# A change to a kernel

A Trainium2 kernel in raw Bass. Each change is traced through the code before it is run; then its result is given, and at the end why.

## The inputs

From the reference program:

~~~python
D_MODEL = 1024
BATCH = 1
SEQ = 256
DEPTH = 2
N_MIXERS = 4
N_MEM = 256
EPS = 1e-6
NEG = -1e30
D_FF = ((8 * D_MODEL // 3 + 255) // 256) * 256
POOL_WINDOWS = (2, 4, 8, 16)
POOL_GROUP = D_MODEL // len(POOL_WINDOWS)
NSA_HEADS = 16
NSA_KV_HEADS = 4
NSA_HEAD_DIM = D_MODEL // NSA_HEADS
NSA_CMP_BLOCK = 32
NSA_CMP_STRIDE = 16
NSA_SEL_BLOCK = 64
NSA_N_SELECT = 16
NSA_WINDOW = 512
NSA_CMP_HIDDEN = 4 * NSA_HEAD_DIM
NSA_Q_BLOCK = 64
NSA_KV_WIDTH = NSA_KV_HEADS * NSA_HEAD_DIM
NSA_FORCE = 1e4
NSA_IN_WIDTH = D_MODEL + 6 * NSA_KV_WIDTH + 3 * NSA_HEADS
GLA_HEADS = 4
GLA_DK = D_MODEL // 2 // GLA_HEADS
GLA_DV = D_MODEL // GLA_HEADS
GLA_GATE_RANK = 16
GLA_TAU = 16.0
GLA_CHUNK = 64
GLA_IN_WIDTH = 2 * GLA_HEADS * GLA_DK + 2 * GLA_HEADS * GLA_DV + GLA_GATE_RANK
CONV_WIDTH = 31
XATTN_HEADS = 4
XATTN_HEAD_DIM = D_MODEL // XATTN_HEADS
F32 = jnp.float32
DEPTH_2 = 1
HEAD_DIM = 64
DIFF_HEADS = 4
DIFF_V_DIM = 2 * HEAD_DIM
DSA_HEADS = 4
DSA_LATENT = 128
def setup_inputs(seed=0):
    out = dict(first_inputs(seed))
    for name, value in second_inputs(seed + 1).items():
        if name != "x":
            out[name + "_2"] = value
    return out
def setup_inputs(seed=0):
    import zlib
    import numpy as np
    out = dict(_drawn_inputs(seed))
    spreads = {}
    factors = {'ffn1_norm': 3.989,
     'mix_norm': 3.039,
     'xattn_norm': 8.0,
     'mem_norm': 8.0,
     'ffn2_norm': 5.268,
     'pool_b': 2.711,
     'norm_mix_2': 4.531,
     'gate_b_2': 8.0,
     'diff_lambda_2': 6.101,
     'diff_subln_2': 8.0,
     'dsa_kv_norm_2': 8.0,
     'norm_mlp_2': 3.582}
    for name, (base, spread) in spreads.items():
        noise = np.random.default_rng([zlib.crc32(name.encode()), seed]).standard_normal(out[name].shape)
        drawn = base * np.exp(spread * noise) if base else spread * noise
        out[name] = __import__('jax').numpy.asarray(drawn.astype(out[name].dtype))
    for name, factor in factors.items():
        out[name] = (out[name] * factor).astype(out[name].dtype)
    return out
~~~

## The kernel

This version passes the check below. Parts that the changes do not touch are left out, as marked.

~~~python
import math
from contextlib import ExitStack
import numpy as np
import concourse.bass as bass
from concourse import mybir
F32 = mybir.dt.float32
F32R = mybir.dt.float32r
ALU = mybir.AluOpType
ACT = mybir.ActivationFunctionType
AX = mybir.AxisListType.X
P = 128
D = 1024
S = 256
T = S // P
KD = D // P
# ... lines 16 to 18 left out
NEG = -1e30
BIG = 3.0e38
# ... lines 21 to 24 left out
COLS = dict(aq=0, ak=512, av=1024, bq=1536, bkv=2048, biq=2176, bik=2432, biw=2464,
            cq=2472, ck=2728, cv=2984, g=3240)
N_BUCKETS, MAX_DISTANCE = 32, 128
TOPK = 64
LAM_INIT = 0.8 - 0.6 * math.exp(-0.3 * 0)
POOL_WINDOWS = (2, 4, 8, 16)
C_IDENT, C_FLIP, C_CAUSAL, C_CMP, C_VIS = 0, 128, 256, 512, 544
C_HOT, C_BAND, C_END = 546, 930, 930 + 4 * 384
# ... lines 33 to 64 left out
    def next(self, slot):
        self.n[slot] += 1
        return self.n[slot]
# ... lines 68 to 70 left out
    def next(self, k=1):
        self.n += k
        return self.n
def build(nc, A, out, upto=None):
    ds = bass.ds
    with ExitStack() as ctx:
        def sb(name, shape, dt=F32):
            return ctx.enter_context(nc.sbuf_tensor(name, shape, dt))
        def sem(name):
            return ctx.enter_context(nc.semaphore(name))
# ... lines 81 to 91 left out
        cst = sb("cst", [P, C_HOT])
# ... lines 93 to 95 left out
        ps = ctx.enter_context(nc.psum_tensor("ps", [P, 8, 512], F32))
# ... lines 97 to 100 left out
        landed = [sem(f"landed{s}") for s in range(SLOTS)]
        hi_ready = [sem(f"hi_ready{s}") for s in range(SLOTS)]
        lo_ready = [sem(f"lo_ready{s}") for s in range(SLOTS)]
        consumed = [sem(f"consumed{s}") for s in range(SLOTS)]
        stage_act, stage_dve = sem("stage_act"), sem("stage_dve")
        x_half = sem("x_half")
        x_in, mem_in, const_in, gain_in = sem("x_in"), sem("mem_in"), sem("const_in"), [sem(f"gain_in{b}") for b in range(2)]
        zero_made, mix_in = sem("zero_made"), sem("mix_in")
        squared, rstd_made, rows_normed = sem("squared"), sem("rstd_made"), sem("rows_normed")
        rows_turned, aT_hi_made, aT_made = sem("rows_turned"), sem("aT_hi_made"), sem("aT_made")
        pool_step, act_step, dve_step = sem("pool_step"), sem("act_step"), sem("dve_step")
        act_evac, dve_evac = sem("act_evac"), sem("dve_evac")
        gate_half, silu_made, hid_made = sem("gate_half"), sem("silu_made"), sem("hid_made")
        hid_turned, hT_hi_made, hT_made = sem("hid_turned"), sem("hT_hi_made"), sem("hT_made")
        scored, maxed, exped, weighed = sem("scored"), sem("maxed"), sem("exped"), sem("weighed")
        probs_turned, probs_kept, pv_done = sem("probs_turned"), sem("probs_kept"), sem("pv_done")
        o_hi, o_kept = sem("o_hi"), sem("o_kept")
        cmp_scored, cmp_centred, cmp_exped, cmp_weighed = (sem(f"cmp_{n}") for n in ("scored", "centred", "exped", "weighed"))
        cmp_turned, cmp_kept = sem("cmp_turned"), sem("cmp_kept")
        pos_in, pos_made, w2_in, gelu_made, cmp_made = (sem(n) for n in ("pos_in", "pos_made", "w2_in", "gelu_made", "cmp_made"))
        cond_in, cond_made = sem("cond_in"), sem("cond_made")
        ada_landed, ada_used, ada_out = ([sem(f"{n}{b}") for b in range(2)] for n in ("ada_landed", "ada_used", "ada_out"))
        ada_in, ada_summed, ones_made = sem("ada_in"), sem("ada_summed"), sem("ones_made")
        hot_in, dist_made, dist_out, skew_in = (sem(n) for n in ("hot_in", "dist_made", "dist_out", "skew_in"))
# ... lines 125 to 131 stand in the diff
        PT = area[:, 6144:8192]
# ... lines 133 to 137 left out
        Pb = [xnf[:, 512 * b:512 * b + 512] for b in range(3)]
# ... lines 139 to 156 left out
        yT = area[:, 0:2048].rearrange("p (k s) -> p k s", k=KD)
# ... lines 158 to 160 left out
        bgate = area[:, 3072:9216].rearrange("p (t n) -> p t n", t=T)
        aqT = area[:, 9216:10240].rearrange("p (k s) -> p k s", k=4)
        akT = area[:, 10240:11264].rearrange("p (k s) -> p k s", k=4)
        av = area[:, 11264:12288].rearrange("p (t n) -> p t n", t=T)
        bqT = area[:, 9216:10240].rearrange("p (k s) -> p k s", k=4)
        kvn = area[:, 10240:10496].rearrange("p (t n) -> p t n", t=T)
        iqT = area[:, 10496:11008].rearrange("p (k s) -> p k s", k=2)
        ikT = area[:, 11008:11264]
        cqT = area[:, 11264:11776].rearrange("p (k s) -> p k s", k=2)
        ckT = area[:, 11776:12288].rearrange("p (k s) -> p k s", k=2)
        cv = area[:, 12288:12800].rearrange("p (t n) -> p t n", t=T)
        iw = area[:, 12800:12816].rearrange("p (t n) -> p t n", t=T)
        bias = area[:, 12816:13840].rearrange("p (h k) -> p h k", h=4)
# ... lines 174 to 176 left out
        PTd = hsf.rearrange("p (h m q) -> p h m q", h=4, m=2)
# ... lines 178 to 184 stand in the diff
        condT = area[:, 13952:13960]
# ... lines 186 to 209 left out
        def program(e):
# ... lines 211 to 238 left out
                    return e.cut()
# ... lines 240 to 252 stand in the diff
            e.merge()
# ... lines 254 to 256 left out
            e.ada(1)
# ... lines 258 to 262 left out
        def _(sp):
            uses = Uses()
            stages = Count()
            def slab(slot, halves, n=None):
# ... lines 267 to 270 left out
                for dst, src in halves:
                    sp.dma_start(dst, src).then_inc(landed[slot], 16)
            def pieces(w, cols, n, pair):
                wv = w.rearrange("(k p) n -> p k n", p=P)
                for s in range(2):
                    d = raw[:, pair + s, 0:4 * n].rearrange("p (k n) -> p k n", k=4)
                    slab(pair + s, [(d[:, :, to:to + m], wv[:, 4 * s:4 * s + 4, c:c + m]) for to, c, m in cols])
            def chunk(w, c0, n, pair):
                wv = w.rearrange("(k p) n -> p k n", p=P)
                for s in range(2):
                    d = raw[:, pair + s, 0:4 * n].rearrange("p (k n) -> p k n", k=4)
                    slab(pair + s, [(d[:, 2 * j:2 * j + 2, :],
                                     wv[:, 4 * s + 2 * j:4 * s + 2 * j + 2, c0:c0 + n]) for j in range(2)])
# ... lines 284 to 298 left out
            class Sp:
# ... lines 300 to 370 left out
                def nsa_attend(self):
                    stages.next()
                    chunk(A["nsa_w_o"][0], 0, 512, 0)
# ... lines 374 to 397 stand in the diff
                    for s in range(2):
# ... lines 399 to 404 left out
                def mlp(self):
# ... lines 406 to 409 left out
                    base = list(uses.n)
# ... lines 411 to 441 left out
        def _(pool):
            stages, steps = Count(), Count()
            squares = Count()
            def enter():
                if stages.n:
                    pool.wait_ge(stage_act, stages.n)
                    pool.wait_ge(stage_dve, stages.n)
                stages.next()
# ... lines 450 to 469 left out
            class Pool:
# ... lines 471 to 524 left out
                def ada(self, part):
                    enter()
                    pool.memset(ones, 1.0).then_inc(ones_made, 1)
                    pool.wait_ge(ones_made, part + 1)
# ... lines 529 to 543 stand in the diff
                    load_skew(1)
                def diff_norm(self):
# ... lines 546 to 553 left out
                def latent(self):
                    enter()
# ... lines 556 to 563 stand in the diff
                    enter()
                    enter()
# ... lines 566 to 576 left out
            pool.wait_ge(pool_step, steps.next())
            pool.memset(minus_half, -0.5).then_inc(pool_step, 1)
            pool.memset(zero.bitcast(F32)[:, :], 0.0).then_inc(zero_made, 1)
            pool.wait_ge(pool_step, steps.next())
            program(Pool())
        @block.scalar
        def _(act):
            stages, steps, uses, done = Count(), Count(), Uses(), Uses()
            c_sq, c_norm, c_turned, c_ffn, c_turn = Count(), Count(), Count(), Count(), Count()
            units, groups = Count(), Count()
            def enter(updates_x=False):
                if stages.n:
                    act.wait_ge(stage_dve, stages.n)
                    act.wait_ge(stage_act, stages.n)
                stages.next()
                fresh[0] = updates_x
                x_updates.next(int(updates_x))
            fresh, x_updates = [False], Count()
            def leave():
                act.drain().then_inc(stage_act, 1)
            arrived = [0] * SLOTS
            def split(slot, n=None, doubled=False, transfers=2):
                if n is None:
                    n = uses.next(slot)
                if type(n) is int:
                    arrived[slot] += 16 * transfers
                    act.wait_ge(landed[slot], arrived[slot])
                else:
                    act.wait_ge(landed[slot], 32 * n + (arrived[slot] - 32 * uses.n[slot]))
                if not (type(n) is int and n == 1):
# ... lines 607 to 613 stand in the diff
                    if c + 1 < count:
                        for s in range(2):
                            split(2 * ((c + 1) % 2) + s, doubled=c + 1 in doubled,
                                  transfers=dict(transfers).get(c + 1, 2))
                    pair = 2 * (c % 2)
                    done.next(pair)
# ... lines 620 to 625 stand in the diff
                    split(s)
            def turned(banks):
                for b in range(banks):
                    act.wait_ge(rows_turned, c_turned.next())
                    t, k = b // 2, 4 * (b % 2)
                    act.activation(aT_hi[:, k:k + 4, t * P:(t + 1) * P],
                                   ps[:, b, :].rearrange("p (k n) -> p k n", k=4), ACT.Copy).then_inc(aT_hi_made, 1)
            class Act:
# ... lines 634 to 663 left out
                    def evac(c, b):
                        if c < 2:
                            return act.activation(kT[:, 4 * c:4 * c + 2, :], ps[:, b, :], ACT.Copy)
                        return act.activation(vm[:, 0, 512 * (c - 2):512 * (c - 1)], ps[:, b, :], ACT.Copy)
# ... lines 668 to 753 left out
                    def evac(c, b):
                        if c < 2:
                            return act.activation(qT[:, 4 * c:4 * c + 2, :], ps[:, b, :], ACT.Copy, scale=0.125)
                        if c < 4:
                            return act.drain()
                        if c < 6:
                            return act.activation((ksT, kwT)[c - 4][:, 0:2, :], ps[:, b, :], ACT.Copy)
                        if c == 6:
                            return act.activation(area[:, 8192:9216].rearrange("p (v t n) -> p t v n", v=2, t=2)[:, 0],
                                                  ps[:, b, :].rearrange("p (v n) -> p v n", v=2), ACT.Copy)
                        return act.activation(gates[:, :, :], ps[:, b, 0:96].rearrange("p (t n) -> p t n", t=2),
                                              ACT.Sigmoid)
# ... lines 766 to 827 left out
                def ada(self, part):
                    enter()
                    if part == 0:
                        act.wait_ge(dist_made, 1)
                        act.activation(dist_rows, ps[0:12, 6, 0:384], ACT.Copy).then_inc(dist_made, 1)
# ... lines 833 to 857 stand in the diff
                def exps(self, u, segs, U):
                    b = 2 * (u % 2)
                    act.wait_ge(maxed, U + 1)
                    for j, (c, n) in enumerate(segs):
                        last = act.activation(Pb[u % 2][:, c:c + n], Pb[u % 2][:, c:c + n], ACT.Exp, scale=-1.0,
                                              bias=nmx[:, b + j:b + j + 1], accum_out=den[:, b + j:b + j + 1])
                    last.then_inc(exped, 1)
                def diff(self):
# ... lines 866 to 869 left out
                    def keep(u):
# ... lines 871 to 874 left out
                        act.activation(PTu[u % 2][:, 0:w], ps[:, 4 + u % 2, 0:w], ACT.Copy).then_inc(probs_kept, 1)
                    def out(u):
                        act.wait_ge(pv_done, groups.n + u + 1)
                        act.activation(oA[:, u % 2, u // 2, :], ps[:, 6 + u % 2, 0:P], ACT.Copy).then_inc(o_hi, 1)
# ... lines 879 to 889 left out
                def diff_norm(self):
                    enter()
                    act.wait_ge(branch_done, 1)
                    act.activation(yT[:, 0:2, :], ps[:, 0, :], ACT.Copy)
                    leave()
                def sparse_inputs(self):
                    enter()
                    def evac(c, b):
# ... lines 898 to 910 stand in the diff
                def latent(self):
# ... lines 912 to 926 stand in the diff
                    w = P * (t + 1)
                    def keep(u):
                        act.wait_ge(probs_turned, units.n + u + 1)
                        act.activation(PTd[:, u, 0:t + 1, :], ps[:, 2 + u % 2, 0:w].rearrange("p (m q) -> p m q", q=P), ACT.Copy)\
# ... lines 931 to 937 left out
                    act.activation(o_lat, ps[:, 4, :], ACT.Copy).then_inc(lat_kept, 1)
# ... lines 939 to 1010 left out
        def _(dve):
            stages, steps, uses, done = Count(), Count(), Uses(), Uses()
            c_norm, c_turned, c_ffn, c_turn = Count(), Count(), Count(), Count()
            units, groups, chunk_no = Count(), Count(), Count()
            def enter():
                if stages.n:
                    dve.wait_ge(stage_dve, stages.n)
                    dve.wait_ge(stage_act, stages.n)
                stages.next()
            def leave():
                dve.drain().then_inc(stage_dve, 1)
            def step(ins):
                ins.then_inc(dve_step, 1)
                dve.wait_ge(dve_step, steps.next())
            def split(slot, n=None, doubled=False):
# ... lines 1026 to 1028 left out
                if doubled:
                    hi, of = twice(slot)
                    lo = wlo[:, slot, :].rearrange("p (g a n) -> p g a n", a=2, n=64)
# ... lines 1032 to 1038 stand in the diff
                    if c + 1 < count:
                        for s in range(2):
                            split(2 * ((c + 1) % 2) + s, doubled=c + 1 in doubled)
                    pair = 2 * (c % 2)
                    done.next(pair)
# ... lines 1044 to 1049 stand in the diff
            def lower(b, dst_hi, dst_lo, src):
                dve.wait_ge(aT_hi_made, c_turned.next())
                dve.tensor_tensor(dst_lo, src, dst_hi, ALU.subtract).then_inc(aT_made, 1)
            def ada_slab(turn, n):
                cs, buf = ada_turns[turn]
# ... lines 1055 to 1072 left out
            class Dve:
# ... lines 1074 to 1099 left out
                    def evac(c, b):
                        if c < 2:
                            return dve.tensor_copy(kT[:, 4 * c + 2:4 * c + 4, :], ps[:, b + 1, :])
                        return dve.tensor_copy(vm[:, 1, 512 * (c - 2):512 * (c - 1)], ps[:, b + 1, :])
# ... lines 1104 to 1172 left out
                    def weigh(u):
                        b = 2 * (u % 3)
                        dve.wait_ge(exped, units.n + u + 1)
                        step(dve.reciprocal(rec[:, b:b + 1], den[:, b:b + 1]))
                        dve.tensor_scalar(Pb[u % 3][:, 0:S], Pb[u % 3][:, 0:S], rec[:, b:b + 1], None, ALU.mult)\
                           .then_inc(weighed, 1)
# ... lines 1179 to 1202 left out
                    def evac(c, b):
                        for t in range(T):
                            at = x[:, t, 512 * c:512 * c + 512]
                            if gated:
                                y = hs[:, t, :]
                                step(dve.tensor_tensor(y, ps[:, b + t, :], out_gate[:, 512 * c:512 * c + 512], ALU.mult))
                                last = dve.tensor_tensor(at, at, y, ALU.add)
                            else:
                                last = dve.tensor_tensor(at, at, ps[:, b + t, :], ALU.add)
                            if t == 0 and c == 1:
                                last.then_inc(x_half, 1)
                        return last
# ... lines 1215 to 1269 left out
                    def weigh(u):
                        t, b = u // 4 % 2, 2 * (u % 3)
                        w, h = P * (t + 1), 4 * (u // 8) + u % 4
                        dve.wait_ge(exped, units.n + u + 1)
                        step(dve.reciprocal(rec[:, b:b + 2], den[:, b:b + 2]))
                        for j in range(2):
                            p = Pb[u % 3][:, w * j:w * j + w]
                            last = dve.tensor_scalar(p, p, rec[:, b + j:b + j + 1], gates[:, t, 3 * h + 1 + j:3 * h + 2 + j],
                                                     ALU.mult, ALU.mult)
                        last.then_inc(weighed, 1)
# ... lines 1280 to 1313 left out
                def ada(self, part):
                    enter()
                    if part == 0:
# ... lines 1317 to 1322 left out
                        step(dve.tensor_tensor(neg_lam, lam2[:, 1:2], lam2[:, 0:1], ALU.subtract))
                        step(dve.tensor_scalar(neg_lam, neg_lam, -LAM_INIT, None, ALU.add))
                    for c in range(6):
# ... lines 1326 to 1353 stand in the diff
                    dve.tensor_scalar(subln, subln, 1.0 - LAM_INIT, None, ALU.mult)
                    leave()
                def diff(self):
# ... lines 1357 to 1368 left out
                    def weigh(u):
                        b, w = 2 * (u % 2), P * (u % 2 + 1)
                        p0, p1 = Pb[u % 2][:, 0:w], Pb[u % 2][:, w:2 * w]
                        dve.wait_ge(exped, units.n + u + 1)
                        step(dve.reciprocal(rec[:, b:b + 2], den[:, b:b + 2]))
                        step(dve.tensor_tensor(rec[:, b + 1:b + 2], rec[:, b + 1:b + 2], neg_lam, ALU.mult))
                        step(dve.tensor_scalar(p1, p1, rec[:, b + 1:b + 2], None, ALU.mult))
                        dve.scalar_tensor_tensor(out=p0, in0=p0, scalar=rec[:, b:b + 1], in1=p1, op0=ALU.mult, op1=ALU.add)\
                           .then_inc(weighed, 1)
# ... lines 1378 to 1385 left out
                def diff_norm(self):
# ... lines 1387 to 1389 left out
                    dve.tensor_reduce(ss8, sq.rearrange("p (u e) -> p u e", u=8), AX.X, ALU.add).then_inc(summed, 1)
# ... lines 1391 to 1393 left out
                    dve.tensor_tensor(o8, o8, subln.unsqueeze(1).to_broadcast([P, 8, P]), ALU.mult).then_inc(branch_kept, 1)
                    dve.wait_ge(branch_done, 1)
                    dve.tensor_copy(yT[:, 2:4, :], ps[:, 1, :].rearrange("p (k n) -> p k n", k=2))
                    leave()
                def sparse_inputs(self):
# ... lines 1399 to 1413 stand in the diff
                def latent(self):
# ... lines 1415 to 1417 left out
                    for t in range(T):
                        last = dve.scalar_tensor_tensor(out=kvn[:, t, :], in0=kvn[:, t, :], scalar=rstd8[:, t:t + 1],
                                                        in1=kv_gain, op0=ALU.mult, op1=ALU.mult)
                    last.then_inc(branch_kept, 1)
                    dve.wait_ge(branch_kept, 3)
                    dve.tensor_copy(kvT, ps[:, 0, 0:S])
                    leave()
                def select(self):
                    enter()
                    base = steps.n
                    at = [0]
                    def each(make):
                        for t in range(T):
                            if at[0] >= T:
                                dve.wait_ge(dve_step, base + at[0] - 1)
                            make(t, P * (t + 1)).then_inc(dve_step, 1)
                            at[0] += 1
                    dve.wait_ge(index_scored, 2)
                    for h in (0, 4, 1, 5, 2, 6, 3, 7):
                        if h < 4:
                            dve.wait_ge(relu_made, h + 1)
                        def weigh(t, w):
                            src = ps[:, 4 * t + h % 4, w * (h // 4):w * (h // 4) + w]
                            wk = work[t]
                            if h == 0:
                                return dve.tensor_scalar(wk, src, iw[:, t, h:h + 1], None, ALU.mult)
                            return dve.scalar_tensor_tensor(out=wk, in0=src, scalar=iw[:, t, h:h + 1], in1=wk,
                                                            op0=ALU.mult, op1=ALU.add)
                        each(weigh)
                    each(lambda t, w: dve.tensor_tensor(work[t], work[t], cst[:, C_CAUSAL + S - w:C_CAUSAL + S], ALU.add))
                    for _ in range(TOPK // 8):
                        each(lambda t, w: dve.max(top8[t], work[t]))
                        each(lambda t, w: dve.match_replace(work[t], top8[t], work[t], -BIG))
                    each(lambda t, w: dve.tensor_scalar(sel[t], work[t], -2.0e38, NEG, ALU.is_gt, ALU.mult))
                    steps.next(at[0])
                    leave()
                def dsa(self, t):
                    enter()
                    w = P * (t + 1)
# ... lines 1457 to 1465 stand in the diff
                    top(0)
# ... lines 1467 to 1569 left out
        def _(pe):
# ... lines 1571 to 1573 left out
            def enter():
                if stages.n:
                    pe.wait_ge(stage_act, stages.n)
                    pe.wait_ge(stage_dve, stages.n)
                stages.next()
# ... lines 1579 to 1605 left out
            def rows(b):
                return [("N", t, 0, 512, ps[:, b + t, :]) for t in range(T)]
            def turned(b):
                return [("T", 128 * j, 128, ps[:, b + j // 2, 256 * (j % 2):256 * (j % 2) + 256]) for j in range(4)]
            def bank():
                return 4 * (chunk_no.n % 2)
# ... lines 1612 to 1620 left out
            class Pe:
# ... lines 1622 to 1848 left out
                def ada(self, part):
# ... lines 1850 to 1853 left out
                        pe.matmul(ps[0:12, 6, 0:384], rel, hot, start=True, stop=True).then_inc(dist_made, 1)
                    pe.wait_ge(ones_made, part + 1)
# ... lines 1856 to 1865 stand in the diff
                    for j in range(2):
# ... lines 1867 to 1876 stand in the diff
                    pe.wait_ge(weighed, U + 1)
                    if u >= 2:
                        pe.wait_ge(probs_kept, U - 1)
                    for m in range(t + 1):
                        last = pe.transpose(ps[:, b, P * m:P * m + P], Pb[u % 2][:, P * m:P * m + P], ident)
                    last.then_inc(probs_turned, 1)
                def diff(self):
# ... lines 1884 to 1912 left out
                def diff_norm(self):
                    enter()
                    pe.wait_ge(branch_kept, 1)
                    for h in range(4):
                        for t in range(T):
                            c = S * (h % 2) + P * t
                            last = pe.transpose(ps[:, h // 2, c:c + P], oA[:, t, h, :], ident)
                    last.then_inc(branch_done, 1)
                def sparse_inputs(self):
# ... lines 1922 to 1933 stand in the diff
                    pe.wait_ge(branch_kept, 2)
# ... lines 1935 to 1950 stand in the diff
                    def score(u):
                        if u >= 2:
                            pe.wait_ge(maxed, units.n + u - 1)
                        pe.matmul(ps[:, u % 2, 0:w], bqT[:, u, t * P:(t + 1) * P], kvT[:, 0:w], start=True, stop=True)\
# ... lines 1955 to 2086 left out
    A = {n: nc.dram_tensor(f"in_{n}", a.shape, F32, kind="ExternalInput").ap() for n, a in arrays.items()}
# ... lines 2088 to 2091 left out
~~~

## The check

Each version is built for the chip and then run in the instruction-level simulator with its race detector on. The run must end, and the outputs must be finite and agree with the reference within bounds. A version can fail by a data race, a semaphore race, a deadlock, NaN or inf, wrong values, a read of memory that it has not written, or a refusal by the build. The simulator fills memory that was never written with NaN and refuses most reads of bytes that still belong to an earlier tile.

## Change 1, to the kernel above

~~~diff
--- before.py
+++ after.py
@@ -125,7 +125,7 @@
         lam_summed, row_in, gate_b_in, bias_turned = (sem(n) for n in ("lam_summed", "row_in", "gate_b_in", "bias_turned"))
         summed, powered, index_scored, lat_kept = (sem(n) for n in ("summed", "powered", "index_scored", "lat_kept"))
         branch_done, branch_kept, mask_row = sem("branch_done"), sem("branch_kept"), sem("mask_row")
-        stored, relu_made = sem("stored"), sem("relu_made")
+        stored, relu_made, index_read = sem("stored"), sem("relu_made"), sem("index_read")
         kT = area[:, 0:2048].rearrange("p (k s) -> p k s", k=KD)
         vm = area[:, 2048:4096].rearrange("p (t d) -> p t d", t=T)
         qT = area[:, 4096:6144].rearrange("p (k s) -> p k s", k=KD)
@@ -178,7 +178,8 @@
         skew = gain[:, 1, :].rearrange("p (h k) -> p h k", h=4)
         PTu = [xnf[:, 1056 + 256 * b:1312 + 256 * b] for b in range(2)]
         o_lat, score_part = xnf[:, 1056:1568], xnf[:, 1568:1824]
-        sel = [Pb[1][:, 256:384], Pb[0][:, 256:512]]
+        sel = [yT[:, 4:5 + t, P * t:P * t + P] for t in range(T)]
+        index_bank = (2, 3, 6, 7)
         work = [xnf[:, 1056:1184], xnf[:, 1184:1440]]
         top8 = [xnf[:, 1824:1832], xnf[:, 1960:1968]]
         subln, kv_gain = xnf[:, 1568:1696], xnf[:, 1832:1960]
@@ -240,13 +241,12 @@
             e.norm(10, turn=False, keep=True)
             e.ada(0)
             e.norm(11, modulate=True)
-            e.gate_inputs()
-            e.diff_inputs()
+            e.wide_inputs()
+            e.diff_bias()
             e.diff()
             e.diff_norm()
             e.sparse_inputs()
             e.latent()
-            e.select()
             e.dsa(0)
             e.dsa(1)
             e.moba()
@@ -374,24 +374,25 @@
                     ada_slabs(1)
                 def skip(self, *_):
                     stages.next()
-                ada = diff = diff_norm = latent = select = dsa = skip
+                ada = diff_bias = diff = diff_norm = latent = dsa = skip
                 def moba(self):
                     stages.next(2)
-                def gate_inputs(self):
+                def wide_inputs(self):
                     stages.next()
-                    for c in range(6):
-                        chunk(A["w_in_2"][0], COLS["g"] + 512 * c, 512, 2 * (c % 2))
-                def diff_inputs(self):
-                    stages.next(2)
-                    for c, n in enumerate(("aq", "ak", "av")):
-                        chunk(A["w_in_2"][0], COLS[n], 512, 2 * (c % 2))
+                    w = A["w_in_2"][0]
+                    chunk(w, COLS["g"], 512, 0)
+                    pieces(w, [(0, COLS["biq"], 256)] + [(256 + 32 * j, COLS["bik"], 32) for j in range(4)]
+                           + [(384, COLS["biw"], 8)], 392, 2)
+                    for c in range(1, 6):
+                        chunk(w, COLS["g"] + 512 * c, 512, 2 * ((c + 1) % 2))
+                    for c, n in enumerate(("aq", "ak", "av"), 7):
+                        chunk(w, COLS[n], 512, 2 * (c % 2))
                 def sparse_inputs(self):
                     stages.next(2)
                     w = A["w_in_2"][0]
                     chunk(w, COLS["bq"], 512, 0)
-                    pieces(w, [(0, COLS["bkv"], 384)] + [(384 + 32 * j, COLS["bik"], 32) for j in range(4)], 512, 2)
+                    pieces(w, [(0, COLS["bkv"], P), (P, COLS["cv"], 256)], 384, 2)
                     chunk(w, COLS["cq"], 512, 0)
-                    pieces(w, [(0, COLS["cv"], 256), (256, COLS["biw"], 8)], 264, 2)
                 def merge(self):
                     stages.next()
                     a = A["w_br_a_2"][0].rearrange("(k p) n -> p k n", p=P)
@@ -529,15 +530,14 @@
                     if part == 0:
                         pool.wait_ge(dist_made, 2)
                         pool.dma_start(dist_dram, dist_rows).then_inc(dist_out, 16)
-                def gate_inputs(self):
+                def wide_inputs(self):
                     enter()
                     for t in range(T):
                         spread(bgate[:, t, :], A["gate_b_2"][0], gate_b_in)
-                def diff_inputs(self):
-                    enter()
                     pool.wait_ge(dist_out, 16)
                     load_skew(0)
                     spread(subln, A["diff_subln_2"][0], row_in)
+                def diff_bias(self):
                     enter()
                 def diff(self):
                     enter()
@@ -556,8 +556,6 @@
                     load_skew(2)
                     pool.wait_ge(summed, 3)
                     power(ss8[:, 0:2], rstd8[:, 0:2], 2, P).then_inc(powered, 1)
-                def select(self):
-                    enter()
                 def dsa(self, t):
                     enter()
                 def moba(self):
@@ -607,7 +605,7 @@
                     act.wait_ge(consumed[slot], n - 1)
                 to, of = twice(slot) if doubled else (whi[:, slot, :], raw[:, slot, :])
                 act.activation(to, of, ACT.Copy).then_inc(hi_ready[slot], 1)
-            def chunks(count, evac, doubled=(), transfers=()):
+            def chunks(count, evac, doubled=(), transfers=(), after=None):
                 for c in range(count):
                     if c + 1 == count and count % 2 == 0:
                         next_slabs()
@@ -620,6 +618,8 @@
                     act.wait_ge(consumed[pair + 1], done.next(pair + 1))
                     evac(c, 4 * (chunk_no.n % 2)).then_inc(act_evac, 1)
                     chunk_no.next()
+                    if after:
+                        after(c)
             chunk_no = Count()
             def next_slabs():
                 for s in range(2):
@@ -833,25 +833,34 @@
                         act.wait_ge(lam_summed, 2)
                         act.activation(lam2, lam2, ACT.Exp).then_inc(dist_made, 1)
                     leave()
-                def gate_inputs(self):
+                def wide_inputs(self):
                     enter()
                     def evac(c, b):
+                        if c == 1:
+                            return act.activation(iqT, ps[:, b, :].rearrange("p (k n) -> p k n", k=2), ACT.Copy)
+                        if c == 7:
+                            act.wait_ge(dist_out, 16)
+                            return act.activation(aqT[:, 0:2, :], ps[:, b, :], ACT.Copy, scale=0.125)
+                        if c == 8:
+                            return act.activation(akT[:, 0:2, :], ps[:, b, :], ACT.Copy)
+                        if c == 9:
+                            return act.activation(av[:, 0, :], ps[:, b, :], ACT.Copy)
+                        at = slice(512 * max(c - 1, 0), 512 * max(c - 1, 0) + 512)
                         act.wait_ge(dve_evac, chunk_no.n + 1)
-                        return act.activation(bgate[:, :, 512 * c:512 * c + 512], bgate[:, :, 512 * c:512 * c + 512], ACT.Sigmoid)
-                    chunks(6, evac)
+                        return act.activation(bgate[:, :, at], bgate[:, :, at], ACT.Sigmoid)
+                    def rectify(c):
+                        for turn, (at, t) in enumerate(((2, 1), (5, 0))):
+                            if c == at:
+                                act.wait_ge(index_scored, turn + 1)
+                                for j in range(4):
+                                    o = ps[:, index_bank[j], 0:2 * P * (t + 1)]
+                                    act.activation(o, o, ACT.Relu).then_inc(relu_made, 1)
+                    chunks(10, evac, transfers=[(1, 6)], after=rectify)
                     leave()
                 def keep_bias(self, b):
                     act.wait_ge(bias_turned, b + 1)
                     act.activation(bias[:, 0:2, :], ps[:, 4, :].rearrange("p (h k) -> p h k", h=2), ACT.Copy)
-                def diff_inputs(self):
-                    enter()
-                    def evac(c, b):
-                        if c < 2:
-                            return act.activation((aqT, akT)[c][:, 0:2, :], ps[:, b, :], ACT.Copy, scale=(0.125, 1.0)[c])
-                        return act.activation(av[:, 0, :], ps[:, b, :], ACT.Copy)
-                    chunks(3, evac)
-                    leave()
-                    next_slabs()
+                def diff_bias(self):
                     enter()
                     self.keep_bias(0)
                     leave()
@@ -898,13 +907,11 @@
                         if c == 0:
                             return act.activation(bqT[:, 0:2, :], ps[:, b, :], ACT.Copy, scale=P ** -0.5)
                         if c == 1:
-                            act.activation(kvn, ps[:, b, 0:256].rearrange("p (t n) -> p t n", t=T), ACT.Copy)
-                            return act.activation(iqT, ps[:, b + 1, :].rearrange("p (k n) -> p k n", k=2), ACT.Copy)
-                        if c == 2:
-                            return act.activation(cqT, ps[:, b, :].rearrange("p (k n) -> p k n", k=2), ACT.Copy, scale=0.125)
-                        return act.activation(cv, ps[:, b:b + 2, 0:256], ACT.Copy)
-                    chunks(4, evac, transfers=[(1, 5)])
-                    leave()
+                            return act.activation(kvn, ps[:, b:b + 2, 0:P], ACT.Copy)
+                        return act.activation(cqT, ps[:, b, :].rearrange("p (k n) -> p k n", k=2), ACT.Copy, scale=0.125)
+                    chunks(3, evac)
+                    leave()
+                    next_slabs()
                     enter()
                     self.keep_bias(1)
                     leave()
@@ -912,15 +919,6 @@
                     enter()
                     for t in range(T):
                         act.activation(score_part[:, P * t:P * t + P], kvn[:, t, :], ACT.Square, accum_out=ss8[:, t:t + 1]).then_inc(summed, 1)
-                    leave()
-                def select(self):
-                    enter()
-                    act.wait_ge(index_scored, 2)
-                    for j in range(4):
-                        for t in range(T):
-                            o = ps[:, 4 * t + j, 0:2 * P * (t + 1)]
-                            last = act.activation(o, o, ACT.Relu)
-                        last.then_inc(relu_made, 1)
                     leave()
                 def dsa(self, t):
                     enter()
@@ -1032,7 +1030,7 @@
                 else:
                     hi, of, lo = whi[:, slot, :], raw[:, slot, :], wlo[:, slot, :]
                 dve.tensor_tensor(lo, of, hi, ALU.subtract).then_inc(lo_ready[slot], 1)
-            def chunks(count, evac, doubled=()):
+            def chunks(count, evac, doubled=(), after=None):
                 for c in range(count):
                     if c + 1 == count and count % 2 == 0:
                         next_slabs()
@@ -1044,6 +1042,8 @@
                     dve.wait_ge(consumed[pair + 1], done.next(pair + 1))
                     evac(c, 4 * (chunk_no.n % 2)).then_inc(dve_evac, 1)
                     chunk_no.next()
+                    if after:
+                        after(c)
             def next_slabs():
                 for s in range(2):
                     split(s)
@@ -1326,28 +1326,50 @@
                         dve.wait_ge(ada_summed, 6 * part + c + 1)
                         dve.tensor_tensor(mod[:, 512 * c:512 * c + 512], ps[:, c, :], ada_bias[:, 512 * c:512 * c + 512], ALU.add)
                     leave()
-                def gate_inputs(self):
-                    enter()
-                    dve.wait_ge(gate_b_in, 32)
+                def wide_inputs(self):
+                    enter()
                     def evac(c, b):
-                        at = bgate[:, :, 512 * c:512 * c + 512]
+                        if c == 1:
+                            dve.tensor_copy(ikT, ps[:, b + 1, 0:S])
+                            return dve.tensor_scalar(iw, ps[:, b + 1, S:S + 16].rearrange("p (t n) -> p t n", t=T), 0.0625,
+                                                     None, ALU.mult)
+                        if c == 7:
+                            dve.wait_ge(dist_out, 16)
+                            return dve.tensor_scalar(aqT[:, 2:4, :], ps[:, b + 1, :].rearrange("p (k n) -> p k n", k=2),
+                                                     0.125, None, ALU.mult)
+                        if c == 8:
+                            return dve.tensor_copy(akT[:, 2:4, :], ps[:, b + 1, :])
+                        if c == 9:
+                            return dve.tensor_copy(av[:, 1, :], ps[:, b + 1, :])
+                        if c == 0:
+                            dve.wait_ge(gate_b_in, 32)
+                        at = bgate[:, :, 512 * max(c - 1, 0):512 * max(c - 1, 0) + 512]
                         return dve.tensor_tensor(at, at, ps[:, b:b + 2, :], ALU.add)
-                    chunks(6, evac)
-                    leave()
+                def index_sums(self, t):
+                    w = P * (t + 1)
+                    wk = work[t]
+                    for h in (0, 4, 1, 5, 2, 6, 3, 7):
+                        if h < 4:
+                            dve.wait_ge(relu_made, 4 * (1 - t) + h + 1)
+                        src = ps[:, index_bank[h % 4], w * (h // 4):w * (h // 4) + w]
+                        if h == 0:
+                            last = dve.tensor_scalar(wk, src, iw[:, t, h:h + 1], None, ALU.mult)
+                        else:
+                            last = dve.scalar_tensor_tensor(out=wk, in0=src, scalar=iw[:, t, h:h + 1], in1=wk,
+                                                            op0=ALU.mult, op1=ALU.add)
+                        if h < 7:
+                            step(last)
+                    last.then_inc(index_read, 1)
+                    dve.wait_ge(index_read, 2 - t)
+                    step(dve.tensor_tensor(wk, wk, cst[:, C_CAUSAL + S - w:C_CAUSAL + S], ALU.add))
+                def index_top(self, t, rounds):
+                    for _ in range(rounds):
+                        step(dve.max(top8[t], work[t]))
+                        step(dve.match_replace(work[t], top8[t], work[t], -BIG))
                 def keep_bias(self, b):
                     dve.wait_ge(bias_turned, b + 1)
                     dve.tensor_copy(bias[:, 2:4, :], ps[:, 5, :].rearrange("p (h k) -> p h k", h=2))
-                def diff_inputs(self):
-                    enter()
-                    def evac(c, b):
-                        if c == 0:
-                            return dve.tensor_scalar(aqT[:, 2:4, :], ps[:, b + 1, :].rearrange("p (k n) -> p k n", k=2), 0.125, None, ALU.mult)
-                        if c == 1:
-                            return dve.tensor_copy(akT[:, 2:4, :], ps[:, b + 1, :])
-                        return dve.tensor_copy(av[:, 1, :], ps[:, b + 1, :])
-                    chunks(3, evac)
-                    leave()
-                    next_slabs()
+                def diff_bias(self):
                     enter()
                     self.keep_bias(0)
                     dve.wait_ge(row_in, 16)
@@ -1399,15 +1421,15 @@
                     enter()
                     def evac(c, b):
                         if c == 0:
-                            return dve.tensor_scalar(bqT[:, 2:4, :], ps[:, b + 1, :].rearrange("p (k n) -> p k n", k=2), P ** -0.5, None, ALU.mult)
+                            return dve.tensor_scalar(bqT[:, 2:4, :], ps[:, b + 1, :].rearrange("p (k n) -> p k n", k=2),
+                                                     P ** -0.5, None, ALU.mult)
                         if c == 1:
-                            return dve.tensor_copy(ikT, ps[:, b + 2, 0:256])
-                        if c == 2:
-                            return dve.tensor_copy(ckT, ps[:, b + 1, :].rearrange("p (k n) -> p k n", k=2))
-                        dve.wait_ge(act_evac, chunk_no.n + 1)
-                        return dve.tensor_scalar(iw, ps[:, b:b + 2, 256:264], 0.0625, None, ALU.mult)
-                    chunks(4, evac)
-                    leave()
+                            dve.wait_ge(act_evac, chunk_no.n + 1)
+                            return dve.tensor_copy(cv, ps[:, b:b + 2, P:P + 256])
+                        return dve.tensor_copy(ckT, ps[:, b + 1, :].rearrange("p (k n) -> p k n", k=2))
+                    chunks(3, evac)
+                    leave()
+                    next_slabs()
                     enter()
                     self.keep_bias(1)
                     leave()
@@ -1457,9 +1479,10 @@
                     def top(u):
                         U, b = units.n + u, 2 * (u % 2)
                         pb = Pb[u % 2][:, 0:w]
+                        blocks = "p (k n) -> p k n"
                         if u >= 2:
                             dve.wait_ge(probs_turned, U - 1)
-                        step(dve.tensor_tensor(pb, bias[:, u, S - w:S], sel[t], ALU.add))
+                        step(dve.tensor_tensor(pb.rearrange(blocks, n=P), bias[:, u, S - w:S].rearrange(blocks, n=P), sel[t], ALU.add))
                         dve.wait_ge(scored, U + 1)
                         dve.tensor_tensor_reduce(pb, ps[:, u % 2, 0:w], pb, -1.0, BIG, ALU.add, ALU.min,
                                                  nmx[:, b:b + 1]).then_inc(maxed, 1)
@@ -1856,10 +1879,31 @@
                     pe.wait_ge(ada_in, 32 * (part + 1))
                     for c in range(6):
                         pe.matmul(ps[:, c, :], ones, ada_parts[:, c, :], start=True, stop=True).then_inc(ada_summed, 1)
-                def gate_inputs(self):
-                    enter()
-                    for c in range(6):
-                        chunk(2 * (c % 2), 512, rows(bank()))
+                def wide_inputs(self):
+                    enter()
+                    def index_scores(t):
+                        w = P * (t + 1)
+                        for h in range(8):
+                            r = slice(32 * (h % 4), 32 * (h % 4) + 32)
+                            pe.matmul(ps[:, index_bank[h % 4], w * (h // 4):w * (h // 4) + w],
+                                      iqT[r, h // 4, t * P:(t + 1) * P], ikT[r, 0:w], start=True, stop=True,
+                                      tile_position=(32 * (h % 4), 0))
+                        pe.drain().then_inc(index_scored, 1)
+                    for c in range(10):
+                        b = bank()
+                        if c == 1:
+                            chunk(2, 392, [("T", P * j, P, ps[:, b, S * j:S * j + S]) for j in range(2)]
+                                  + [("T", 256, P, ps[:, b + 1, 0:S])]
+                                  + [("N", t, 384, 8, ps[:, b + 1, S + 8 * t:S + 8 * t + 8]) for t in range(T)])
+                        else:
+                            chunk(2 * (c % 2), 512, turned(b) if c in (7, 8) else rows(b))
+                        if c == 2:
+                            pe.wait_ge(act_evac, chunk_no.n - 1)
+                            pe.wait_ge(dve_evac, chunk_no.n - 1)
+                            index_scores(1)
+                        if c == 5:
+                            pe.wait_ge(index_read, 1)
+                            index_scores(0)
                 def turn_bias(self, b):
                     enter()
                     pe.wait_ge(skew_in, 16 * (b + 1))
@@ -1867,10 +1911,7 @@
                         last = pe.matmul(ps[:, 4 + j, :], cst[:, C_FLIP:C_FLIP + P], skew[:, 2 * j:2 * j + 2, :],
                                          start=True, stop=True)
                     last.then_inc(bias_turned, 1)
-                def diff_inputs(self):
-                    enter()
-                    for c in range(3):
-                        chunk(2 * (c % 2), 512, turned(bank()) if c < 2 else rows(bank()))
+                def diff_bias(self):
                     self.turn_bias(0)
                 def turn_probs(self, u, t, b, src=None):
                     U = units.n + u
@@ -1922,12 +1963,8 @@
                     enter()
                     chunk(0, 512, turned(bank()))
                     b = bank()
-                    chunk(2, 512, [("N", t, 0, P, ps[:, b, P * t:P * t + P]) for t in range(T)]
-                          + [("T", P + P * j, P, ps[:, b + 1, S * j:S * j + S]) for j in range(2)]
-                          + [("T", 384, P, ps[:, b + 2, 0:S])])
+                    chunk(2, 384, [("N", t, 0, 384, ps[:, b + t, 0:384]) for t in range(T)])
                     chunk(0, 512, turned(bank()))
-                    b = bank()
-                    chunk(2, 264, [("N", t, 0, 264, ps[:, b + t, 0:264]) for t in range(T)])
                     self.turn_bias(1)
                 def latent(self):
                     enter()
@@ -1935,16 +1972,6 @@
                     for t in range(T):
                         last = pe.transpose(ps[:, 0, P * t:P * t + P], kvn[:, t, :], ident)
                     last.then_inc(branch_kept, 1)
-                def select(self):
-                    enter()
-                    for t in range(T):
-                        w = P * (t + 1)
-                        for h in range(8):
-                            r = slice(32 * (h % 4), 32 * (h % 4) + 32)
-                            last = pe.matmul(ps[:, 4 * t + h % 4, w * (h // 4):w * (h // 4) + w],
-                                             iqT[r, h // 4, t * P:(t + 1) * P], ikT[r, 0:w], start=True, stop=True,
-                                             tile_position=(32 * (h % 4), 0))
-                    pe.drain().then_inc(index_scored, 2)
                 def dsa(self, t):
                     enter()
                     w = P * (t + 1)
~~~

### Trace

1. Hunks in order.
 - Names: a new semaphore `index_read`. `sel` moves to `yT[:, 4:5 + t, P * t:P * t + P]`. `index_bank = (2, 3, 6, 7)`.
 - `program`: `gate_inputs` and `diff_inputs` become `wide_inputs` and `diff_bias`. `e.select()` goes.
 - Sp: ten chunks in `wide_inputs`, chunk 1 being 392 columns in slots 2 and 3; three chunks in `sparse_inputs`.
 - Pool: the loads of skew and `subln` move into `wide_inputs`; `select` goes.
 - Act: `chunks` gains `after`; `wide_inputs` runs ten chunks with `rectify`; `sparse_inputs` drops to three and calls `next_slabs`; `select` goes.
 - Dve: `chunks` gains `after`; `wide_inputs`, `index_sums` and `index_top` appear; `sparse_inputs` has three chunks; `dsa` reads `sel` as blocks.
 - Pe: `wide_inputs` runs ten chunks, with `index_scores(1)` after c = 2 and `index_scores(0)` after c = 5; `select` goes.

2. Sp stage counting. The old order counted `gate_inputs` 1 and `diff_inputs` 2. The new order counts `wide_inputs` 1 and `diff_bias = skip` 1. The other engines enter twice in place of three times, so the count still follows. The old `select` skip leaves together with the call.

3. Transfers for chunk 1. `pieces` issues one `biq`, four `bik` and one `biw` half per slot, six DMAs of 16 each, so `landed` rises by 96. Act's `transfers=[(1, 6)]` makes `arrived` grow by 16 * 6 = 96. The column offsets are 0 to 256, 256 to 384 and 384 to 392, which fill 392. In `sparse_inputs` the second chunk has two halves, the default of 2. These counts agree.

4. Pool's moved loads. `load_skew(0)` writes the `skew` view of `gain`, and `spread(subln, ...)` writes `xnf[:, 1568:1696]`. Both now come after the `enter()` of `wide_inputs`, which waits on `stage_act` and `stage_dve` for every earlier stage, `norm(11)` included. The `pool.wait_ge(dist_out, 16)` is kept ahead of `load_skew(0)`. The bodies of `spread` and `load_skew` are left out, so nothing more is claimed about them.

5. Dve's `wide_inputs`, line by line. After the diff it holds `enter()`, then `def evac(c, b):` with branches for c = 1, 7, 8, 9, 0 and the general case, ending in the unchanged `return dve.tensor_tensor(at, at, ps[:, b:b + 2, :], ALU.add)`. The lines that followed, `chunks(6, evac)` and `leave()`, are both deleted, and the next added line is `def index_sums(self, t):`. Does some other line of the method run the chunks? The hunk header says 50 new lines: 3 of context, 2 for the new `def` and `enter`, 17 from `def evac` through its last `return`, 17 for `index_sums`, 4 for `index_top`, 3 for `keep_bias`, 1 for `def diff_bias` and 3 of context make 50. No line is hidden there. The method therefore only enters and defines a function that is never called.

6. Are `index_sums` and `index_top` called elsewhere? The later Dve hunks (`sparse_inputs`, `dsa`) contain no call, and code left out is unchanged from a version in which those names did not exist. So `index_read` is never incremented and no write to the new `sel` is executed. The old `Dve.select`, which has the only printed write of `sel`, stays defined but `program` no longer calls it.

7. Dve's own stage count. Let Dve have completed n stages before `wide_inputs`, so `stage_dve` ends at n. `wide_inputs` calls `enter()`, which waits for n and sets `stages.n` to n + 1. No `leave()` follows, so `stage_dve` stays n. Next is `diff_bias`, whose `enter()` emits `dve.wait_ge(stage_dve, stages.n)`, that is, a wait for n + 1. The printed increment of `stage_dve` is `dve.drain().then_inc(stage_dve, 1)` in Dve's `leave`, and the next one stands behind this wait in Dve's own stream. Dve waits on itself for ever. This does not depend on timing.

8. Do the other engines stall too? Act at c = 0 takes the general branch and issues `act.wait_ge(dve_evac, chunk_no.n + 1)`. That increment would come from `evac(c, ...).then_inc(dve_evac, 1)` inside Dve's `chunks`, which is not run. Act never reaches its `leave`. Slots 2 and 3 get no `lo_ready` for chunk 1, since the low split is also made inside Dve's `chunks`; the body of Pe's `chunk` is left out, so its exact wait is not quoted. Pe's later `pe.wait_ge(index_read, 1)` at c = 5 has no setter in any case. Pool's `diff_bias` `enter()` needs both stage counts and stalls as well. No engine can release another.

9. Could something fail before the stall? At build, each name that `program` calls, `wide_inputs` and `diff_bias`, exists on Sp, Pool, Act, Dve and Pe. `sel[1]` is `yT[:, 4:6, 128:256]`, shape [P, 2, 128], and matches `pb.rearrange(blocks, n=P)` at w = 256; `sel[0]` is [P, 1, 128] and matches w = 128. `cv` from `ps[:, b:b + 2, P:P + 256]` is [P, 2, 256], its declared shape. `iw` from 16 columns is [P, 2, 8]. Each operand is PSUM or SBUF on Act or Dve, which may read both. The matmul outputs of chunk 1 lie in banks b and b + 1, at most 512 columns each. No refusal shows in these.

10. Memory access before the stall. Act's chunk 0 stops ahead of its sigmoid, and Dve issues no compute at all in the stage. Pool's DMA into `bgate` therefore has no Dve reader left to race. The `sel` mask that was never computed would be read in `dsa`, but Dve cannot get past `diff_bias`, so that fault is not reached.

11. Weighing. Two faults exist: the missing `chunks` and `leave` in Dve's `wide_inputs`, and the unwritten `sel`. The first comes first and holds on every schedule: Dve waits for a `stage_dve` count that only its own later instructions could supply, while Act waits for `dve_evac`. The forecast is a deadlock, with the run unable to end.

Verdict before the run: it deadlocks (chance of passing: 2 in 100).

### Result

The version deadlocked.

~~~text
DeadlockException: Deadlock detected!
simulate(): machine quiescent with 6 timeline(s) still parked — deadlock:
  Core 0: DVE waits for an instruction of its own.
  The program has branches, so an instruction said to be still to come may never run.
  Core 0: DVE is stuck at I-3830 (EventSemaphore, just before kernel.py:1371): stage_dve (Sem117) is 30 and must be >= 31. DVE I-3834 (Drain, just before kernel.py:1387) would add 1, but comes 3 instructions after this wait, on the same engine; 15 more instructions would add to it.
  Core 0: PE is stuck at I-8210 (EventSemaphore, just before kernel.py:1603): lo_ready2 (Sem110) is 55 and must be >= 56. DVE I-3947 (TensorTensor, kernel.py:1032) would add 1, but comes 84 instructions after I-3830, where DVE is stuck; 3 more instructions would add to it.
  Core 0: ACT is stuck at I-2056 (Activation, kernel.py:850): dve_evac (Sem136) is 26 and must be >= 27. DVE I-3951 (TensorScalarPtr, kernel.py:1424) would add 1, but comes 86 instructions after I-3830, where DVE is stuck; 4 more instructions would add to it.
  Core 0: PL is stuck at I-1002 (EventSemaphore, just before kernel.py:460): stage_act (Sem116) is 30 and must be >= 31. ACT I-2145 (Drain, just before kernel.py:862) would add 1, but comes 60 instructions after I-2056, where ACT is stuck; 16 more instructions would add to it.
  Core 0: SP is stuck at I-575 (DMACopy, kernel.py:272): lo_ready2 (Sem110) is 55 and must be >= 56. DVE I-3947 (TensorTensor, kernel.py:1032) would add 1, but comes 84 instructions after I-3830, where DVE is stuck; 3 more instructions would add to it.
~~~

## Trying a fix

Step 7 found it: Dve's `wide_inputs` lacks `leave()`, so `stage_dve` stays 30 while `diff_bias` needs 31. Step 5's missing `chunks` explains ACT's `dve_evac` 26 of 27 and `lo_ready2` 55 of 56 for PE and SP. Step 6 adds unwritten `sel` and the unset `index_read`.

~~~diff
--- before.py
+++ after.py
@@ -1346,4 +1346,15 @@
                         at = bgate[:, :, 512 * max(c - 1, 0):512 * max(c - 1, 0) + 512]
                         return dve.tensor_tensor(at, at, ps[:, b:b + 2, :], ALU.add)
+                    def pick(c):
+                        t = int(c < 5)
+                        if c in (2, 5):
+                            self.index_sums(t)
+                        if c in (3, 4, 6, 7):
+                            self.index_top(t, TOPK // 16)
+                        if c in (4, 7):
+                            step(dve.tensor_scalar(sel[t], work[t].rearrange("p (k n) -> p k n", n=P), -2.0e38, NEG,
+                                                   ALU.is_gt, ALU.mult))
+                    chunks(10, evac, after=pick)
+                    leave()
                 def index_sums(self, t):
                     w = P * (t + 1)
~~~

Ten chunks supply the splits and evacuations, and `leave()` supplies the stage count. Sums follow chunks 2 and 5, matching `rectify`, and finish before `akT` overwrites `iqT` and `ikT` at chunk 8. Each row tile gets 4 + 4 rounds, the full `TOPK // 8`, then its `sel`. The main risk is a left-out tile sharing bytes with `sel` or `work`, or an overlap with `dist_rows` at chunk 1. The counts agree, so a pass is likely. Chance of passing: 80 in 100.

The patched version passed the check.

The pass confirms that the supplied chunks, callback and `leave()` end the stall, and that sums after chunks 2 and 5 keep every count; the patched version was not run on a chip. It cures the fault, adds no cross-engine wait beyond those that the change planned, and gives up no part of it. No run tested the `sel` write alone. `Dve.select`, still defined but no longer called, could be deleted.

## Why change 1 failed

An engine's stream is in order, so a wait met only by its own later instruction never ends; the rule comes from the code and the message. Before the change, `chunks(6, evac)` and `leave()` in Dve's `gate_inputs` kept the pairing. A chip would hang too (not run): the Trainium skill's page on debugging hangs lists unsatisfiable semaphore waits as a cause.

The trace in hindsight. The forecast of a deadlock was right. Steps 5 and 7 decided it: the count of 50 lines showed no hidden call, and the missing `leave()` gave the self-wait. Step 8's stall of ACT is confirmed, and the wait that it left open for PE is settled: PE is parked on `lo_ready2`. Step 4 left the bodies of `spread` and `load_skew` unjudged. The second fault, the unwritten `sel`, was not reached in the failing run; the patched version writes `sel[1]` at c = 4 and `sel[0]` at c = 7, both before `dsa` reads them.

To carry over. When a stage is merged or rewritten separately for each engine, check on every engine that counts its own finished stages, here Act and Dve, that each `enter()` still has its `leave()`; Pool and Pe only wait for those counts and need none. Check on every engine that its chunks are still run and that a newly defined callback or helper that the stage relies on is actually called.
